# A change to a kernel

A Trainium2 kernel in raw Bass for eight cores. Each change is traced through the code before it is run; then its result is given, and at the end why.

## The inputs

From the reference program:

~~~python
D_MODEL = 1024
BATCH = 1
SEQ = 1024
DEPTH = 2
N_MIXERS = 4
HEAD_DIM = 64
N_HEADS = D_MODEL // HEAD_DIM
D_FF = 4 * D_MODEL
Q_BLOCK = 128
ROPE_THETA = 500000.0
ROT_DIM = HEAD_DIM // 4
RMS_EPS = 1e-6
NEG_INF = -1e30
FORCE_SCORE = 1e9
POOL_WINDOWS = (2, 4, 8, 16)
POOL_GROUP = D_MODEL // len(POOL_WINDOWS)
CONV_WIDTH = 3
NSA_KV_HEADS = 4
NSA_GROUP = N_HEADS // NSA_KV_HEADS
CMP_BLOCK = 32
CMP_STRIDE = 16
SLC_BLOCK = 64
SLC_TOPK = 16
WIN = 512
CMP_HIDDEN = 256
kernel_name = "hybrid_fox_pool_conv_nsa_trunk"
~~~

The reference program's inputs, by name, type and shape, before any split over the cores:

~~~text
x: float32 [1, 1024, 1024]
positions: int32 [1024]
l0_norm_mix: float32 [1024]
l0_fox_w_qkv: float32 [1024, 3072]
l0_fox_w_f: float32 [1024, 16]
l0_fox_b_f: float32 [16]
l0_fox_w_o: float32 [1024, 1024]
l0_norm_mlp: float32 [1024]
l0_mlp_w1: float32 [1024, 4096]
l0_mlp_w2: float32 [4096, 1024]
l1_norm_mix: float32 [1024]
l1_pool_w: float32 [4, 256, 256]
l1_pool_scale: float32 [1024]
l1_norm_mlp: float32 [1024]
l1_mlp_w1: float32 [1024, 4096]
l1_mlp_w2: float32 [4096, 1024]
l2_norm_mix: float32 [1024]
l2_conv_w_in: float32 [1024, 3072]
l2_conv_w: float32 [3, 1024]
l2_conv_w_out: float32 [1024, 1024]
l2_norm_mlp: float32 [1024]
l2_mlp_w1: float32 [1024, 4096]
l2_mlp_w2: float32 [4096, 1024]
l3_norm_mix: float32 [1024]
l3_nsa_w_in: float32 [1024, 2608]
l3_nsa_cmp_pe_k: float32 [32, 64]
l3_nsa_cmp_w1_k: float32 [2048, 256]
l3_nsa_cmp_w2_k: float32 [256, 64]
l3_nsa_cmp_pe_v: float32 [32, 64]
l3_nsa_cmp_w1_v: float32 [2048, 256]
l3_nsa_cmp_w2_v: float32 [256, 64]
l3_nsa_w_o: float32 [1024, 1024]
l3_norm_mlp: float32 [1024]
l3_mlp_w1: float32 [1024, 4096]
l3_mlp_w2: float32 [4096, 1024]
final_norm: float32 [1024]
~~~

## The kernel

This version passes the check below. Parts that the changes do not touch are left out, as marked.

~~~python
from contextlib import ExitStack
import itertools
import numpy as np
import concourse.bass as bass
from concourse import mybir
F32 = mybir.dt.float32
F32R = mybir.dt.float32r
ACT = mybir.ActivationFunctionType
ALU = mybir.AluOpType
CORES = 8
T = 1024
D = 1024
P = 128
KD = D // P
HEADS = 16
HD = 64
PAIRS = HEADS // 2
FF = 4096
NF = FF // P
WINDOWS = (2, 4, 8, 16)
HALO = max(WINDOWS)
OWN = T // CORES
QN = OWN + HALO
Q2 = 2 * QN
FIRST_Q = T - QN
NT = T // P
HALF = 512
VQ = 256
VG = VQ + HEADS
V0_ORDER = (4, 5, 6, 7, 0, 1, 2, 3)
X_PIECES = [(0, HALF, HALF + 2 * P), (0, HALF + 2 * P, T), (0, 0, HALF)] + [(k, 0, T) for k in range(1, KD)]
FIRST_PIECES = len(X_PIECES) - KD + 1
SCALE = HD ** -0.5
EPS = 1e-6
NEG = -1e30
KB = 1024
ARENA = 206 * KB
RING_A, RING_B = 4, 16
SQ_BUFS = 3
STAT_BEHIND = 0
SPLIT_AHEAD = 14
STAT_AT = 14
O_EARLY = 2
O_AHEAD = 5
O_LAST = 4
GROUP = HALF // P
STACK = (slice(0, HALO), slice(32, 32 + HALO), slice(64, 64 + HALO))
STACKED = STACK[2].stop
GROUPS = NF // GROUP
FIRST_GROUPS = 3
KPAIRS = KD // 2
POOL_AT = 6
POOL_EARLY = 1
POOL_BEFORE_STAT = 2
WINDOWS_AHEAD = 4
IDLE_FIRST, IDLE_ROW, IDLE_POOL = 2, 2, 1
FIRST_LIMIT = 8
FIRST_AHEAD = 2
UP1_AHEAD = 15
TAIL_AHEAD = 8
def unit_order():
    order = [("k", 0), ("q", 0)]
    for p in range(PAIRS - 1):
        order += [("q", p + 1), ("k", p + 1)]
        if p in (2, 4):
            order += [("v", p // 2, 0), ("v", p // 2, 1)]
    order += [("v", 3, 0), ("v", 3, 1)]
    order += [("o", j) for j in range(KD)]
    order += [("up0", f) for f in range(NF)]
    for j in range(KD):
        order += [("dn0", j, part) for part in range(NF // KD)]
        if j == POOL_AT:
            order.append(("pool", 0))
    order.append(("pool", 1))
    order += [("up1", c, kk) for kk in range(KPAIRS) for c in range(FIRST_GROUPS)]
    for c in range(FIRST_GROUPS, GROUPS):
        order += [("up1", c, kk) for kk in range(KPAIRS)]
        if c > FIRST_GROUPS:
            order += [("dn1", (c - FIRST_GROUPS - 1) * GROUP + i) for i in range(GROUP)]
    order += [("dn1", f) for f in range((GROUPS - FIRST_GROUPS - 1) * GROUP, NF)]
    return order
UNITS = unit_order()
U = {name: n for n, name in enumerate(UNITS)}
FIRST_B = U["o", 0]
PLAIN = ("o",)
SPLITS = list(itertools.accumulate(int(name[0] not in PLAIN) for name in UNITS))
UP1_ORDER = [name for name in UNITS if name[0] == "up1"]
def build(nc, weights, w_vg, x_t, x_own, b_f, gains, pool_scale, key_cols, mask, tri_in, ident_in, band_in, band_halo_in,
          gain_out, out):
    ctx = ExitStack()
    with ctx:
        def sem(name):
            return ctx.enter_context(nc.semaphore(name))
        base = (nc.sbuf_base + 31) // 32 * 32
        ctx.enter_context(nc.sbuf_tensor("arena", [P, ARENA // 4], F32))
        def at(name, shape, dt, off):
            return nc.alloc_sbuf_tensor_at(name, shape, dt, offset=base + off)
# ... lines 98 to 100 left out
        gain_sb = at("gains", [P, 4 * KD], F32, 3840)
# ... lines 102 to 110 left out
        xr = at("residual", [P, KD * QN], F32, 7 * KB)
        sq_r = at("residual_squares", [P, KD * QN], F32, 7 * KB + 4608)
        GT = NT * HEADS
# ... lines 114 to 117 left out
        XG = 16 * KB
        xg = at("x_gain_parts", [P, 2 * KD * T], F32R, XG)
        VK = 80 * KB
# ... lines 121 to 124 left out
        RA = 112 * KB
        LP = 144 * KB
# ... lines 127 to 132 left out
        OT = 180 * KB
        o_sb = at("attn_out", [P, PAIRS * QN], F32, OT)
        HT = 189 * KB
        q_sb = [at(f"queries{i}", [P, QN], F32, HT + 576 * i) for i in range(2)]
        SC = HT + 4608
# ... lines 138 to 141 left out
        q_half = at("q_half", [P, QN], F32, SC + 8640)
        diag = at("rstd_diagonals", [P, 2 * P], F32, SC)
        idle_in = at("idle_operand", [P, HALF], F32, SC + 1024)
        h_t = at("h_parts", [P, KD * Q2], F32R, HT)
        g_t = at("pool_in_parts", [P, KD * Q2], F32R, OT)
        hid = at("hidden_parts", [P, NF * Q2], F32R, LP)
        z_hi, z_lo = (at(n, [P, D], F32R, HT + 4 * KB * i) for i, n in enumerate(("pool_z_hi", "pool_z_lo")))
        m_t = at("mlp1_in_parts", [P, KD * 2 * OWN], F32R, LP)
        band_hi, band_lo = (at(n, [P, len(WINDOWS) * OWN], F32R, LP + 8 * KB + 2 * KB * i) for i, n in enumerate(
# ... lines 151 to 155 left out
        x_nat = at("x_nat", [P, D], F32, HT)
        y_nat = at("y_nat", [P, D], F32, HT + 4 * KB)
        S2 = 198 * KB
        half_sb = [at(f"half_sb{i}", [P, 2 * QN], F32, S2 + 1152 * i) for i in range(2)]
        act_sb = [at(f"act_sb{i}", [P, 2 * QN], F32, S2 + 2304 + 1152 * i) for i in range(3)]
        both_sb = at("down_halves", [P, 2 * QN], F32, S2)
        z_stack = [at(f"pool_z_halo_parts{g}", [STACKED, 2 * P], F32R, off) for g, off in enumerate(
            (S2 + 1152, S2 + 3200, S2 + 6400, 1536))]
        y_sq = at("y_squares", [P, HALF], F32, S2)
        st_row = at("rstd_own_row", [P, QN], F32, S2 + 5760)
        st_ms = at("own_mean_square", [P, QN], F32, 1536)
        def ring_slot(n, off):
            return (at(f"w_raw{n}", [P, 1024], F32, off), at(f"w_lo{n}", [P, 1024], F32R, off),
                    at(f"w_hi{n}", [P, 1024], F32R, off + 4 * KB))
# ... lines 170 to 174 left out
        slot_q0 = ring_slot("q0", LP + 18432)
        def slot_of(u):
            if u == 1:
                return slot_q0
            return ring_a[(u + RING_A - 1) % RING_A] if u < FIRST_B else ring_b[(u - FIRST_B) % RING_B]
        ps = ctx.enter_context(nc.psum_tensor("acc", [P, 8 * HALF], F32))
        def bank(b, n=HALF):
            return ps[:, b * HALF:b * HALF + n]
# ... lines 183 to 190 left out
        w_hi, w_lo, dn0_used, up1_used, dn1_used = (sem(n) for n in ("w_hi", "w_lo", "dn0_used", "up1_used", "dn1_used"))
# ... lines 192 to 205 left out
        pv_full, o_done = sem("pv_full"), sem("o_done")
        o_full, dn0_full, z_full = sem("o_full"), sem("dn0_full"), sem("z_full")
        x1_step, x2_step, x3_done = sem("x1_step"), sem("x2_step"), sem("x3_done")
        h_hi, h_lo, g_hi, g_lo, m_hi, m_lo = (sem(n) for n in ("h_hi", "h_lo", "g_hi", "g_lo", "m_hi", "m_lo"))
        sq1_step, sq2_done, sq2_added, sq3_done = (sem(n) for n in ("sq1_step", "sq2_done", "sq2_added", "sq3_done"))
        o_stat, dn0_stat, pool_stat = sem("o_stat"), sem("dn0_stat"), sem("pool_stat")
        inv1_step, inv3_step = sem("inv1_step"), sem("inv3_step")
        up_full, up_half, up_sum, up_relu, up_sq, hid_hi, hid_lo = (sem(n) for n in (
            "up_full", "up_half", "up_sum", "up_relu", "up_sq", "hid_hi", "hid_lo"))
        stacks_zeroed = sem("stacks_zeroed")
        z_hi_done, z_lo_done, z_twice_done, band_hi_done, band_lo_done, pooled = (sem(n) for n in (
            "z_hi_done", "z_lo_done", "z_twice_done", "band_hi_done", "band_lo_done", "pooled"))
# ... lines 218 to 229 left out
        PROJ = {name: n for n, name in enumerate(proj)}
        K1_BANK, COL_BANK = 7, 3
        LATER_V_BANKS = (4, 5, 0, 1, 2, 3, 4, 5)
        V_PAIR = {1: 2, 2: 4, 3: PAIRS - 1}
# ... lines 234 to 241 left out
        def proj_bank(n):
            return proj_banks[n]
        PV_BANKS, SUM_BANKS = [6] * (PAIRS - 1) + [4], [6] * (PAIRS - 1) + [5]
        def score_psum(t, half):
            return bank(t // 2 % 2 * 2 + half)[:, t % 2 * QN:(t % 2 + 1) * QN]
        def sum_psum(p):
            return bank(SUM_BANKS[p])[:, QN:Q2]
        O_BANKS, DN0_BANKS = tuple(range(KD)), (6, 7)
        O_STAT_BANK, DN0_STAT_BANKS, POOL_STAT_BANK = 7, (4, 5), 5
        def z_psum(g):
            return bank(g)[:, 0:2 * P], bank(g)[0:HALO, 2 * P:4 * P]
        def pooled_psum(j):
            return bank(4 + j % 4, P)
        BAND_HALVES = [slice(i * 2 * OWN, (i + 1) * 2 * OWN) for i in range(2)]
        SS = VG + 16
        def xr_cols(j, first=0):
            return slice(j * QN + first, (j + 1) * QN)
        def tokens3(a, n, j0, j1, c0, c1):
            return a[:, :].rearrange("p (k n) -> p k n", n=n)[:, j0:j1, c0:c1]
        def up_banks(i):
            v = ps[:, 2 * (i % 3) * HALF:(2 * (i % 3) + 2) * HALF].rearrange("p (b n) -> p b n", n=HALF)
            return v[:, :, 0:QN], v[:, :, QN:Q2]
        def used(u):
            name = UNITS[u]
            what = name[0]
            if what in "vkq":
                last = {"v": ("v", name[1], NT - 1), "k": ("k", name[1], 1), "q": name}[what]
                return proj_full, PROJ[last] + 1
            if what == "o":
                return o_full, name[1] + 1
            if what == "up0":
                return up_full, name[1] // 2 + 1
            if what == "dn0":
                parts = NF // KD - 1
                return (dn0_used, parts * name[1] + name[2] + 1) if name[2] < parts else (dn0_full, name[1] + 1)
            if what == "pool":
                return z_full, 2 * name[1] + 2
            if what == "up1":
                return up1_used, UP1_ORDER.index(name) + 1
            return dn1_used, name[1] + 1
        def split_limits():
# ... lines 283 to 286 left out
            limits["dn0", KD - 1] = limits["dn0", KD - 2]
            for j in range(KD):
                limits["pool", j] = limits["dn0", KD - 1] + max(0, j - WINDOWS_AHEAD + 1)
            for i in range(NF // 2):
                limits["up0", i, 0] = U["up0", 2 * i] + min(5 + i, SPLIT_AHEAD)
                limits["up0", i, 1] = U["up0", 2 * i] + 1 + min(5 + i, SPLIT_AHEAD)
            limits["first"] = U["up1", FIRST_GROUPS - 1, KPAIRS - 1] + FIRST_LIMIT
            limits["up1", FIRST_GROUPS - 1] = limits["first"] + FIRST_AHEAD
            for c in range(FIRST_GROUPS, GROUPS):
# ... lines 296 to 301 left out
        LIMIT = split_limits()
        @block.sync
        def _(sp):
# ... lines 305 to 346 left out
            for u in range(RING_A, len(UNITS)):
                load_unit(u)
                if u == RING_A + 1:
                    sp.wait_ge(ncol_done, 1)
                    sp.dma_start(xr[:, :], x_own).then_inc(xr_s, 16)
                if u == U["up1", FIRST_GROUPS, 0]:
                    sp.wait_ge(dn0_full, KD)
# ... lines 354 to 360 left out
        def _(gp):
            gp.memset(ones[:, :], 1.0).then_inc(consts_ready, 1)
            gp.memset(idle_in[:, :], 1.0).then_inc(idle_ready, 1)
            gp.memset(gate_e[:, 0:HEADS], 0.0).then_inc(e_zeroed, 1)
            for p in range(PAIRS):
                gp.wait_ge(max_step, 3 * p + 3)
                gp.partition_all_reduce(max_all[:, :], max_tmp[p % 2][:, 0:Q2], P, bass.bass_isa.ReduceOp.max).then_inc(max_done, 1)
            n = KD * QN
            gp.wait_ge(x1_step, KD)
            gp.wait_ge(up_full, 4)
            gp.tensor_tensor(sq_r[:, :], xr[:, :], xr[:, :], ALU.mult).then_inc(sq1_step, 1)
            for step in range(3):
                n //= 2
                gp.wait_ge(sq1_step, step + 1)
                gp.tensor_tensor(sq_r[:, 0:n], sq_r[:, 0:n], sq_r[:, n:2 * n], ALU.add).then_inc(sq1_step, 1)
            gp.wait_ge(hid_lo, NF // 2)
            gp.wait_ge(inv1_step, 2)
            for g in range(len(WINDOWS)):
                gp.memset(z_stack[g][:, :].bitcast(F32), 0.0).then_inc(stacks_zeroed, 1)
            for j in range(1, KD - 1):
                if j == 1:
                    gp.wait_ge(sq2_done, 1)
                else:
                    gp.wait_ge(sq2_added, j - 1)
                gp.wait_ge(sq2_done, j + 1)
                gp.tensor_tensor(sq_r[:, 0:QN], sq_r[:, 0:QN], sq_r[:, j * QN:(j + 1) * QN], ALU.add).then_inc(sq2_added, 1)
            gp.wait_ge(dn0_full, KD)
            gp.memset(band_stack[:, :].bitcast(F32), 0.0).then_inc(stacks_zeroed, 1)
        def split_wait(eng, u):
            if u < FIRST_B:
                eng.wait_ge(w_in_a[(u + RING_A - 1) % RING_A], 16 * (u // RING_A + 1))
            else:
                b = u - FIRST_B
                eng.wait_ge(w_in_b[b % RING_B], 16 * (b // RING_B + 1))
        @block.scalar
        def _(act):
            split_at = [0]
            def split_until(n):
                for u in range(split_at[0], min(n, len(UNITS))):
                    split_at[0] = u + 1
                    if UNITS[u][0] in PLAIN:
                        continue
                    raw, _, hi = slot_of(u)
                    split_wait(act, u)
                    act.activation(hi[:, :], raw[:, :], ACT.Copy).then_inc(w_hi, 1)
            def root(i, n, ms, rt):
                act.wait_ge(ms_done, i + 1)
                act.activation(rt[:, 0:n], ms[:, 0:n], ACT.Sqrt).then_inc(rt_done, 1)
            def v_part(q, t):
                n = PROJ["v", q, t]
                act.wait_ge(proj_full, n + 1)
                if q == 0:
                    act.wait_ge(gate_step, 1 if t >= 4 else 2)
                elif t == 0:
                    act.wait_ge(pv_full, 2 * q)
                act.activation(v_sb[:, t * VQ:(t + 1) * VQ], bank(proj_bank(n), VQ), ACT.Copy,
                               scale=rstd_col[:, t:t + 1]).then_inc(v_done, 1)
            def k_part(p, c):
                n = PROJ["k", p, c]
                act.wait_ge(proj_full, n + 1)
                act.activation(k_sb[:, c * HALF:(c + 1) * HALF], bank(proj_bank(n)), ACT.Copy).then_inc(k_done, 1)
            def q_halves(p):
                n = PROJ["q", p]
                act.wait_ge(proj_full, n + 1)
                if p:
                    act.wait_ge(q_step, 2 * p - 1)
                act.activation(q_half[:, :], ps[:, proj_bank(n) * HALF + QN:proj_bank(n) * HALF + Q2], ACT.Copy).then_inc(q_half_done, 1)
# ... lines 428 to 462 left out
            def logits(p, t):
                act.wait_ge(s_full, NT // 2 * p + t // 2 + 1)
                for half in range(2):
                    act.activation(logit[p % 2][:, t * Q2 + half * QN:t * Q2 + (half + 1) * QN], score_psum(t, half), ACT.Identity,
                                   bias=ncol[:, t * HEADS + 2 * p + half:t * HEADS + 2 * p + half + 1],
                                   scale=key_scale[:, t:t + 1]).then_inc(s_used, 1)
            def probs(p, h):
                act.wait_ge(sub_done, 2 * p + h + 1)
                c = slice(h * NT * Q2 // 2, (h + 1) * NT * Q2 // 2)
                act.activation(logit[p % 2][:, c], logit[p % 2][:, c], ACT.Exp).then_inc(exp_done, 1)
# ... lines 473 to 525 left out
            for j in range(KD):
                split_until(LIMIT["o", j])
                act.wait_ge(x1_step, j + 1)
                act.activation(h_t[:, j * Q2:j * Q2 + QN], xr[:, xr_cols(j)], ACT.Copy, scale=gain_sb[:, KD + j:KD + j + 1]).then_inc(h_hi, 1)
            def hid_part(i):
                act.wait_ge(up_sq, i + 1)
                act.activation(tokens3(hid, Q2, 2 * i, 2 * i + 2, 0, QN), act_sb[i % 3][:, :].rearrange("p (b n) -> p b n", n=QN),
                               ACT.Copy).then_inc(hid_hi, 1)
            act.activation(fin[:, 6:7], ones[:, 0:1], ACT.Sqrt).then_inc(consts_ready, 1)
            for i in range(NF // 2):
                a = act_sb[i % 3]
                act.wait_ge(up_full, i + 1)
                if i >= 2:
                    act.wait_ge(up_sum, i - 1)
                act.activation(half_sb[i % 2][:, :].rearrange("p (b n) -> p b n", n=QN), up_banks(i)[1], ACT.Copy).then_inc(up_half, 1)
                if i:
                    hid_part(i - 1)
                split_until(LIMIT["up0", i, 0])
                act.wait_ge(up_sum, i + 1)
                act.activation(a[:, :], a[:, :], ACT.Relu).then_inc(up_relu, 1)
                split_until(LIMIT["up0", i, 1])
                act.wait_ge(up_relu, i + 1)
                act.activation(a[:, :], a[:, :], ACT.Square).then_inc(up_sq, 1)
            hid_part(NF // 2 - 1)
            def z_part(g):
                act.wait_ge(z_full, g + 1)
                act.wait_ge(stacks_zeroed, len(WINDOWS))
                own, halo = z_psum(g)
                act.activation(z_stack[g][STACK[0], :], halo, ACT.Copy).then_inc(z_hi_done, 1)
                act.activation(z_hi[:, g * 2 * P:(g + 1) * 2 * P], own, ACT.Copy).then_inc(z_hi_done, 1)
                act.wait_ge(z_hi_done, 2 * g + 1)
                act.activation(z_stack[g][STACK[2], :], z_stack[g][STACK[0], :].bitcast(F32), ACT.Copy).then_inc(z_twice_done, 1)
            for j in range(KD):
                act.wait_ge(x2_step, 3 * j + 3)
                act.activation(sq_r[:, j * QN:(j + 1) * QN], xr[:, xr_cols(j)], ACT.Square).then_inc(sq2_done, 1)
                act.activation(g_t[:, j * Q2:j * Q2 + QN], xr[:, xr_cols(j)], ACT.Copy,
                               scale=gain_sb[:, 2 * KD + j:2 * KD + j + 1]).then_inc(g_hi, 1)
                if j == POOL_AT:
                    for g in range(POOL_EARLY):
# ... lines 565 to 572 left out
            for c in BAND_HALVES:
                act.activation(band_hi[:, c], band[:, c], ACT.Copy, scale=pool_rstd[:, 0:1]).then_inc(band_hi_done, 1)
                if c.start == 0:
                    act.wait_ge(stacks_zeroed, len(WINDOWS) + 1)
                    for r in STACK[0:2]:
                        act.activation(band_stack[r, :], band_halo[:, :], ACT.Copy, scale=pool_rstd[0:HALO, 1:2]).then_inc(band_hi_done, 1)
            for g in range(POOL_BEFORE_STAT, len(WINDOWS)):
                z_part(g)
            for j in range(KD):
                act.wait_ge(x3_done, j + 1)
                act.activation(m_t[:, j * 2 * OWN:j * 2 * OWN + OWN], xr[:, xr_cols(j, HALO)], ACT.Copy,
                               scale=gain_sb[:, 3 * KD + j:3 * KD + j + 1]).then_inc(m_hi, 1)
                act.activation(sq_r[:, j * OWN:(j + 1) * OWN], xr[:, xr_cols(j, HALO)], ACT.Square).then_inc(sq3_done, 1)
                split_until(LIMIT["pool", j])
            split_until(LIMIT["first"])
            for b in range(2):
                act.wait_ge(nat_full, b + 1)
                act.activation(x_nat[:, b * HALF:(b + 1) * HALF], bank(4 + b), ACT.Copy).then_inc(nat_done, 1)
            def positive(c):
                act.wait_ge(up1_used, UP1_ORDER.index(("up1", c, KPAIRS - 1)) + 1)
                if c >= 3:
                    act.wait_ge(turned, c - 2)
                act.activation(hid_nat[c % 3][:, :], bank(c % 4), ACT.Relu).then_inc(relu1, 1)
                act.wait_ge(relu1, c + 1)
                act.activation(hid_nat[c % 3][:, :], hid_nat[c % 3][:, :], ACT.Square).then_inc(sq1, 1)
            def hid1_part(c):
                act.wait_ge(turned, c + 1)
                if c >= 3:
                    act.wait_ge(dn1_used, GROUP * (c - 2))
                act.activation(tokens3(hid1[c % 3], 2 * OWN, 0, GROUP, 0, OWN), bank(4 + c % 2).rearrange("p (i n) -> p i n", n=OWN),
                               ACT.Copy).then_inc(hid1_hi, 1)
# ... lines 604 to 624 left out
        def _(dve):
            split_at = [0]
            def split_until(n):
                for u in range(split_at[0], min(n, len(UNITS))):
                    split_at[0] = u + 1
                    if UNITS[u][0] in PLAIN:
                        continue
                    raw, lo, hi = slot_of(u)
                    dve.wait_ge(w_hi, SPLITS[u])
                    dve.tensor_tensor(lo[:, :], raw[:, :], hi[:, :].bitcast(F32), ALU.subtract).then_inc(w_lo, 1)
# ... lines 635 to 647 left out
            def q_scaled(p):
                dve.wait_ge(q_half_done, p + 1)
                dve.tensor_tensor(q_sb[p % 2][:, :], bank(proj_bank(PROJ["q", p]), QN), q_half[:, :], ALU.add).then_inc(q_step, 1)
                dve.wait_ge(q_step, 2 * p + 1)
                if p == 0:
                    dve.wait_ge(row_done, 1)
                dve.tensor_tensor(q_sb[p % 2][:, :], q_sb[p % 2][:, :], rstd_row[:, :], ALU.mult).then_inc(q_step, 1)
            def squares_sum(k):
                if k >= 2:
                    dve.wait_ge(sq_added, k - 1)
                dve.wait_ge(sq_done, k + 1)
                dve.tensor_tensor(sq_sum[:, :], (sq_x[0] if k == 1 else sq_sum)[:, :], sq_x[k % SQ_BUFS][:, :], ALU.add).then_inc(sq_added, 1)
# ... lines 660 to 676 left out
            def gate_rows(t0, t1):
                dve.tensor_tensor(g3(gate_z)[:, t0:t1], ps[:, :].rearrange("p (t n) -> p t n", n=HALF)[:, t0:t1, VQ:VG],
                                  rstd_col[:, t0:t1].unsqueeze(2).broadcast_to([P, t1 - t0, HEADS]), ALU.mult).then_inc(gate_step, 1)
# ... lines 680 to 710 left out
            def inverse_sums(p):
                dve.wait_ge(sum_full, p + 1)
                if p:
                    dve.wait_ge(o_done, p)
                dve.reciprocal(row_inv[:, :], sum_psum(p)).then_inc(inv_done, 1)
            def attn_out(p):
                dve.wait_ge(inv_done, p + 1)
                dve.wait_ge(pv_full, p + 1)
                dve.tensor_tensor(o_sb[:, p * QN:(p + 1) * QN], bank(PV_BANKS[p], QN), row_inv[:, :], ALU.mult).then_inc(o_done, 1)
# ... lines 720 to 734 left out
            def shifted(p, h):
                dve.wait_ge(max_done, p + 1)
                v = logit[p % 2][:, :].rearrange("p (t n) -> p t n", n=Q2)[:, h * NT // 2:(h + 1) * NT // 2, :]
                dve.tensor_tensor(v, v, max_all[:, :].unsqueeze(1).broadcast_to([P, NT // 2, Q2]),
                                  ALU.subtract).then_inc(sub_done, 1)
            def sums(p):
                n = NT * Q2
                dve.wait_ge(exp_done, 2 * p + 2)
                if p:
                    dve.wait_ge(sum_full, p)
                for step in range(3):
                    n //= 2
                    if step:
                        dve.wait_ge(sum_step, 3 * p + step)
                    a = logit[p % 2] if step == 0 else sum_tmp
                    dve.tensor_tensor(sum_tmp[:, 0:n], a[:, 0:n], a[:, n:2 * n], ALU.add).then_inc(sum_step, 1)
# ... lines 751 to 788 left out
            for j in range(KD):
                x = xr[:, xr_cols(j)]
                dve.wait_ge(o_full, j + 1)
                dve.tensor_tensor(x, bank(O_BANKS[j], QN), x, ALU.add).then_inc(x1_step, 1)
                split_until(LIMIT["o", j])
                dve.wait_ge(h_hi, j + 1)
                dve.scalar_tensor_tensor(h_t[:, j * Q2 + QN:(j + 1) * Q2], x, gain_sb[:, KD + j:KD + j + 1],
                                         h_t[:, j * Q2:j * Q2 + QN].bitcast(F32), ALU.mult, ALU.subtract).then_inc(h_lo, 1)
            def hid_part(i):
                dve.wait_ge(hid_hi, i + 1)
                dve.tensor_tensor(tokens3(hid, Q2, 2 * i, 2 * i + 2, QN, Q2), act_sb[i % 3][:, :].rearrange("p (b n) -> p b n", n=QN),
                                  tokens3(hid, Q2, 2 * i, 2 * i + 2, 0, QN).bitcast(F32), ALU.subtract).then_inc(hid_lo, 1)
            for i in range(NF // 2):
                dve.wait_ge(up_half, i + 1)
                if i >= 3:
                    dve.wait_ge(hid_lo, i - 2)
                dve.tensor_tensor(act_sb[i % 3][:, :].rearrange("p (b n) -> p b n", n=QN), up_banks(i)[0],
                                  half_sb[i % 2][:, :].rearrange("p (b n) -> p b n", n=QN), ALU.add).then_inc(up_sum, 1)
                split_until(LIMIT["up0", i, 0])
                if i:
                    hid_part(i - 1)
                split_until(LIMIT["up0", i, 1])
                if i == STAT_AT // 2 + 2:
                    dve.wait_ge(o_stat, 1)
                    dve.tensor_scalar(st_ms[:, :], bank(O_STAT_BANK, QN), 1.0 / D, EPS, ALU.mult, ALU.add).then_inc(inv1_step, 1)
                    dve.wait_ge(inv1_step, 1)
                    dve.reciprocal(st_row[:, :], st_ms[:, :]).then_inc(inv1_step, 1)
            hid_part(NF // 2 - 1)
            def z_part(g):
                own, halo = z_psum(g)
                c = slice(g * 2 * P, (g + 1) * 2 * P)
                dve.wait_ge(z_hi_done, 2 * g + 2)
                dve.tensor_tensor(z_lo[:, c], own, z_hi[:, c].bitcast(F32), ALU.subtract).then_inc(z_lo_done, 1)
                dve.tensor_tensor(z_stack[g][STACK[1], :], halo, z_stack[g][STACK[0], :].bitcast(F32), ALU.subtract).then_inc(z_lo_done, 1)
            dve.wait_ge(inv1_step, 2)
            for j in range(KD):
                x = xr[:, xr_cols(j)]
                dve.wait_ge(dn0_full, j + 1)
                dve.tensor_tensor(both_sb[:, :].rearrange("p (b n) -> p b n", n=QN),
                                  bank(DN0_BANKS[j % 2], Q2).rearrange("p (b n) -> p b n", n=QN),
                                  st_row[:, :].unsqueeze(1).broadcast_to([P, 2, QN]), ALU.mult).then_inc(x2_step, 1)
                for half in range(2):
                    dve.wait_ge(x2_step, 3 * j + 1 + half)
                    dve.tensor_tensor(x, both_sb[:, half * QN:(half + 1) * QN], x, ALU.add).then_inc(x2_step, 1)
                dve.wait_ge(g_hi, j + 1)
                dve.scalar_tensor_tensor(g_t[:, j * Q2 + QN:(j + 1) * Q2], x, gain_sb[:, 2 * KD + j:2 * KD + j + 1],
                                         g_t[:, j * Q2:j * Q2 + QN].bitcast(F32), ALU.mult, ALU.subtract).then_inc(g_lo, 1)
                if j == POOL_AT:
                    for g in range(POOL_EARLY):
# ... lines 838 to 842 left out
            for i, c in enumerate(BAND_HALVES):
                dve.wait_ge(band_hi_done, 1 if i == 0 else 4)
                dve.scalar_tensor_tensor(band_lo[:, c], band[:, c], pool_rstd[:, 0:1], band_hi[:, c].bitcast(F32), ALU.mult,
                                         ALU.subtract).then_inc(band_lo_done, 1)
                if i == 0:
                    dve.wait_ge(band_hi_done, 2)
                    dve.scalar_tensor_tensor(band_stack[STACK[2], :], band_halo[:, :], pool_rstd[0:HALO, 1:2],
                                             band_stack[STACK[0], :].bitcast(F32), ALU.mult, ALU.subtract).then_inc(band_lo_done, 1)
            def m_part(j):
                dve.wait_ge(m_hi, j + 1)
                dve.scalar_tensor_tensor(m_t[:, j * 2 * OWN + OWN:(j + 1) * 2 * OWN], xr[:, xr_cols(j, HALO)],
                                         gain_sb[:, 3 * KD + j:3 * KD + j + 1], m_t[:, j * 2 * OWN:j * 2 * OWN + OWN].bitcast(F32),
                                         ALU.mult, ALU.subtract).then_inc(m_lo, 1)
            dve.wait_ge(pscale_s, 16)
            for j in range(KD):
                x = xr[:, xr_cols(j, HALO)]
                dve.wait_ge(pooled, j + 1)
                dve.scalar_tensor_tensor(x, pooled_psum(j), pscale_sb[:, j:j + 1], x, ALU.mult, ALU.add).then_inc(x3_done, 1)
                if POOL_EARLY + j + 1 < len(WINDOWS):
                    z_part(POOL_EARLY + j + 1)
# ... lines 863 to 866 left out
            def hid1_part(c):
                dve.wait_ge(hid1_hi, c + 1)
                h = hid1[c % 3]
                dve.tensor_tensor(tokens3(h, 2 * OWN, 0, GROUP, OWN, 2 * OWN), bank(4 + c % 2).rearrange("p (i n) -> p i n", n=OWN),
                                  tokens3(h, 2 * OWN, 0, GROUP, 0, OWN).bitcast(F32), ALU.subtract).then_inc(hid1_lo, 1)
# ... lines 872 to 910 left out
        def _(pe):
            xg_hi_t = lambda k, c0, n: xg[:, k * T + c0:k * T + c0 + n]
            xg_lo_t = lambda k, c0, n: xg[:, (KD + k) * T + c0:(KD + k) * T + c0 + n]
            def bank_free(n):
                if proj_bank(n) < 4:
                    pe.wait_ge(s_used, 2 * NT * (V_PAIR[proj[n][1]] + 1) - 4 * (proj_bank(n) < 2))
                    return
                name = proj[max(m for m in range(n) if proj_bank(m) == proj_bank(n))]
                pe.wait_ge(*{"v": lambda: (v_done, NT * name[1] + (V0_ORDER.index(name[2]) if name[1] == 0 else name[2]) + 1),
                             "k": lambda: (k_done, 2 * name[1] + name[2] + 1),
                             "q": lambda: (q_step, 2 * name[1] + 1)}[name[0]]())
# ... lines 922 to 936 left out
            def values(q, t):
                for k in range(KD):
                    value_step(q, t, k)
# ... lines 940 to 953 left out
            def keys(p, c):
                for k in range(KD):
                    key_step(p, c, k)
# ... lines 957 to 973 left out
            def sums(p):
                pe.wait_ge(sum_step, 3 * p + 3)
                if SUM_BANKS[p] in PV_BANKS[:p]:
                    pe.wait_ge(o_done, p)
                if p == PAIRS - 1:
                    pe.wait_ge(v_done, NT * (PAIRS // 2))
                for half in range(2):
                    mm = pe.matmul(sum_psum(p)[half * HD:(half + 1) * HD, :], ones[:, 0:HD], sum_tmp[:, half * QN:(half + 1) * QN],
                                   start=True, stop=True)
                mm.then_inc(sum_full, 1)
# ... lines 984 to 1006 left out
            def weighted_values(p):
# ... lines 1008 to 1012 left out
                for t in range(NT):
                    pe.wait_ge(v_done, NT * (p // 2) + t + 1 if p > 1 else NT)
                    if t % 4 == 0:
                        pe.wait_ge(exp_done, 2 * p + t // 4 + 1)
                    for half in range(2):
                        c, q = t * VQ + p % 2 * P + half * HD, t * Q2 + half * QN
                        mm = pe.matmul(out_v[half * HD:(half + 1) * HD, :], v_sb[:, c:c + HD], logit[p % 2][:, q:q + QN],
                                       start=(t == 0), stop=(t == NT - 1))
                mm.then_inc(pv_full, 1)
            def token_step(dst, w, lo, hi, src, k, first, last):
                wide = lambda: pe.matmul(dst[:, 0:Q2], hi[:, w], src[:, k * Q2:(k + 1) * Q2], start=first, stop=last)
                if first:
                    wide()
                mm = pe.matmul(dst[:, 0:QN], lo[:, w], src[:, k * Q2:k * Q2 + QN], start=False, stop=False)
                return mm if first else wide()
            def idle(b, n, src):
                for _ in range(n):
                    pe.matmul(bank(b), ones[:, :], src[:, :], start=True, stop=True)
# ... lines 1031 to 1034 left out
                def first_row(tiles):
                    pe.wait_ge(vg_hi_done, 1)
                    pe.wait_ge(xg_hi, n + 1)
                    for t in tiles:
                        pe.matmul(bank(t, VG), xg_hi_t(0, t * P, P), vg_hi[:, 0:VG], start=True, stop=False)
                    pe.wait_ge(xg_lo, n + 1)
                    for t in tiles:
                        pe.matmul(bank(t, VG), xg_lo_t(0, t * P, P), vg_hi[:, 0:VG], start=False, stop=False)
                    pe.wait_ge(vg_lo_done, 1)
                    for t in tiles:
                        pe.matmul(bank(t, VG), xg_hi_t(0, t * P, P), vg_lo[:, 0:VG], start=False, stop=False)
# ... lines 1046 to 1098 left out
            def attn_product(j, k):
                u = U["o", j]
                if k == 0:
                    split_wait(pe, u)
                if j == 0 or k == PAIRS - 1:
                    pe.wait_ge(o_done, k + 1)
                mm = pe.matmul(bank(O_BANKS[j], QN), slot_of(u)[0][:, k * P:(k + 1) * P], o_sb[:, k * QN:(k + 1) * QN],
                               start=(k == 0), stop=(k == PAIRS - 1))
                if k == PAIRS - 1:
                    mm.then_inc(o_full, 1)
# ... lines 1109 to 1116 left out
            def up(f, k):
                i, half = divmod(f, 2)
                u = U["up0", f]
                _, lo, hi = slot_of(u)
                if k == 0:
                    pe.wait_ge(w_lo, SPLITS[u])
                    if half == 0 and i >= 3:
                        pe.wait_ge(up_sum, i - 2)
                if f == 0:
                    pe.wait_ge(h_lo, max(k + 1, 2))
                mm = token_step(bank(2 * (i % 3) + half), slice(k * P, (k + 1) * P), lo, hi, h_t, k, k == 0, k == KD - 1)
                if half and k == KD - 1:
                    mm.then_inc(up_full, 1)
            for k in range(KD):
                up(0, k)
# ... lines 1132 to 1138 left out
            def pool_product(g):
                u = U["pool", g // 2]
                _, lo, hi = slot_of(u)
                pe.wait_ge(w_lo, SPLITS[u])
                pe.wait_ge(g_lo, 2 * g + 2)
                pe.wait_ge(up_sum, NF // 2)
                for out_z, first, last in zip(z_psum(g), (HALO, 0), (QN, HALO)):
                    for kt in range(2):
                        x = (2 * g + kt) * Q2
# ... lines 1148 to 1153 left out
            def pool_windows(j):
# ... lines 1155 to 1161 left out
                pe.wait_ge(band_hi_done, 3)
                pe.wait_ge(band_lo_done, 2 if g < 2 else 3)
                if j >= 4:
                    pe.wait_ge(x3_done, j - 3)
# ... lines 1166 to 1169 left out
            pe.wait_ge(inv1_step, 1)
            for j in range(KD):
                if j >= 2:
                    pe.wait_ge(x2_step, 3 * (j - 2) + 1)
                for part in range(NF // KD):
                    u = U["dn0", j, part]
                    _, lo, hi = slot_of(u)
                    pe.wait_ge(w_lo, SPLITS[u])
                    for kk in range(KD):
                        k = part * KD + kk
                        if j == 0 and k % 2 == 0:
                            pe.wait_ge(hid_lo, k // 2 + 1)
                        mm = token_step(bank(DN0_BANKS[j % 2]), slice(kk * P, (kk + 1) * P), lo, hi, hid, k, k == 0, k == NF - 1)
                    mm.then_inc(*((dn0_used, 1) if part < NF // KD - 1 else (dn0_full, 1)))
                if j == POOL_AT:
                    for g in range(POOL_EARLY):
                        pool_product(g)
            def stat(first, last, start):
                for i, c in enumerate((HALO, 0)):
                    mm = pe.matmul(bank(DN0_STAT_BANKS[i], 1), sq_r[:, first + c:first + c + P], ones[:, 0:1], start=start, stop=last)
                mm.then_inc(dn0_stat, 1)
# ... lines 1191 to 1198 left out
            def up_group(c, k):
                u = U["up1", c, k // 2]
                _, lo, hi = slot_of(u)
                if k % 2 == 0:
                    pe.wait_ge(w_lo, SPLITS[u])
                if k == 0 and c >= 4:
                    pe.wait_ge(relu1, c - 3)
# ... lines 1206 to 1212 left out
            def turn(c):
                pe.wait_ge(sq1, c + 1)
                if c >= 2:
                    pe.wait_ge(hid1_lo, c - 1)
                else:
                    pe.wait_ge(nat_done, c + 1)
                if c == 1:
                    pe.wait_ge(inv3_step, 1)
                for i in range(GROUP):
                    mm = pe.transpose(bank(4 + c % 2)[:, i * P:(i + 1) * P], hid_nat[c % 3][:, i * P:(i + 1) * P], ident[:, :])
                mm.then_inc(turned, 1)
# ... lines 1224 to 1281 left out
    first = (CORES - 1 - core) * OWN
# ... lines 1283 to 1296 left out
    def tiles(w, c0, n):
        return w.reshape(-1, P, w.shape[1])[:, :, c0:c0 + n].transpose(1, 0, 2).reshape(P, -1)
# ... lines 1299 to 1303 left out
        "up0": lambda f: tiles(w1_0, f * P, P),
        "dn0": lambda j, part: tiles(w2_0[part * D:(part + 1) * D], j * P, P),
# ... lines 1306 to 1310 left out
def kernel(**inputs):
# ... lines 1312 to 1326 left out
    for core in range(CORES):
# ... lines 1328 to 1339 left out
    args = [nc.dram_tensor(f"in_{n}", cores[0][n].shape, F32, kind="ExternalInput").ap() for n in names]
    args.append(nc.dram_tensor("out", (OWN, D), F32, kind="ExternalOutput").ap())
# ... lines 1342 to 1345 left out
~~~

## The check

Each version is built for the chip and then run in the instruction-level simulator with its race detector on. The run must end, and the outputs must be finite and agree with the reference within bounds. A version can fail by a data race, a semaphore race, a deadlock, NaN or inf, wrong values, a read of memory that it has not written, or a refusal by the build. The simulator fills memory that was never written with NaN and refuses most reads of bytes that still belong to an earlier tile. The race detector takes semaphore waits and drains, with what follows from them, as order. Queue order serves between TensorE's matmuls and transposes, except in the row-tile case below; on another engine it does not order a compute instruction's write after an earlier compute instruction's read, whatever the distance. It also counts as data races, when nothing orders them, two engines on one PSUM bank and 32-partition quadrant, reads included; two matmuls from different row tiles of one tiling mode into one bank and quadrant; and two Pool instructions in which different Q7 cores both read or both write the same 16 partitions, the cores being counted from each operand's start partition. A wait on an engine's compute instruction covers its earlier compute instructions. Most reads of SBUF or PSUM bytes last written under another tensor's name are refused, padding included.

## Change 1, to the kernel above

~~~diff
--- before.py
+++ after.py
@@ -82,7 +82,7 @@
 UNITS = unit_order()
 U = {name: n for n, name in enumerate(UNITS)}
 FIRST_B = U["o", 0]
-PLAIN = ("o",)
+PLAIN = ("o", "up0", "dn0")
 SPLITS = list(itertools.accumulate(int(name[0] not in PLAIN) for name in UNITS))
 UP1_ORDER = [name for name in UNITS if name[0] == "up1"]
 def build(nc, weights, w_vg, x_t, x_own, b_f, gains, pool_scale, key_cols, mask, tri_in, ident_in, band_in, band_halo_in,
@@ -142,9 +142,9 @@
         q_half = at("q_half", [P, QN], F32, SC + 8640)
         diag = at("rstd_diagonals", [P, 2 * P], F32, SC)
         idle_in = at("idle_operand", [P, HALF], F32, SC + 1024)
-        h_t = at("h_parts", [P, KD * Q2], F32R, HT)
+        h_t = at("mlp_in", [P, KD * QN], F32, HT)
         g_t = at("pool_in_parts", [P, KD * Q2], F32R, OT)
-        hid = at("hidden_parts", [P, NF * Q2], F32R, LP)
+        hid = at("hidden", [P, NF * QN], F32, LP)
         z_hi, z_lo = (at(n, [P, D], F32R, HT + 4 * KB * i) for i, n in enumerate(("pool_z_hi", "pool_z_lo")))
         m_t = at("mlp1_in_parts", [P, KD * 2 * OWN], F32R, LP)
         band_hi, band_lo = (at(n, [P, len(WINDOWS) * OWN], F32R, LP + 8 * KB + 2 * KB * i) for i, n in enumerate(
@@ -156,9 +156,8 @@
         x_nat = at("x_nat", [P, D], F32, HT)
         y_nat = at("y_nat", [P, D], F32, HT + 4 * KB)
         S2 = 198 * KB
-        half_sb = [at(f"half_sb{i}", [P, 2 * QN], F32, S2 + 1152 * i) for i in range(2)]
+        down_sb = at("down_scaled", [P, QN], F32, S2)
         act_sb = [at(f"act_sb{i}", [P, 2 * QN], F32, S2 + 2304 + 1152 * i) for i in range(3)]
-        both_sb = at("down_halves", [P, 2 * QN], F32, S2)
         z_stack = [at(f"pool_z_halo_parts{g}", [STACKED, 2 * P], F32R, off) for g, off in enumerate(
             (S2 + 1152, S2 + 3200, S2 + 6400, 1536))]
         y_sq = at("y_squares", [P, HALF], F32, S2)
@@ -206,12 +205,12 @@
         pv_full, o_done = sem("pv_full"), sem("o_done")
         o_full, dn0_full, z_full = sem("o_full"), sem("dn0_full"), sem("z_full")
         x1_step, x2_step, x3_done = sem("x1_step"), sem("x2_step"), sem("x3_done")
-        h_hi, h_lo, g_hi, g_lo, m_hi, m_lo = (sem(n) for n in ("h_hi", "h_lo", "g_hi", "g_lo", "m_hi", "m_lo"))
+        h_done, hid_done = sem("h_done"), sem("hid_done")
+        g_hi, g_lo, m_hi, m_lo = (sem(n) for n in ("g_hi", "g_lo", "m_hi", "m_lo"))
         sq1_step, sq2_done, sq2_added, sq3_done = (sem(n) for n in ("sq1_step", "sq2_done", "sq2_added", "sq3_done"))
         o_stat, dn0_stat, pool_stat = sem("o_stat"), sem("dn0_stat"), sem("pool_stat")
         inv1_step, inv3_step = sem("inv1_step"), sem("inv3_step")
-        up_full, up_half, up_sum, up_relu, up_sq, hid_hi, hid_lo = (sem(n) for n in (
-            "up_full", "up_half", "up_sum", "up_relu", "up_sq", "hid_hi", "hid_lo"))
+        up_full, up_relu = sem("up_full"), sem("up_relu")
         stacks_zeroed = sem("stacks_zeroed")
         z_hi_done, z_lo_done, z_twice_done, band_hi_done, band_lo_done, pooled = (sem(n) for n in (
             "z_hi_done", "z_lo_done", "z_twice_done", "band_hi_done", "band_lo_done", "pooled"))
@@ -260,7 +259,7 @@
             return a[:, :].rearrange("p (k n) -> p k n", n=n)[:, j0:j1, c0:c1]
         def up_banks(i):
             v = ps[:, 2 * (i % 3) * HALF:(2 * (i % 3) + 2) * HALF].rearrange("p (b n) -> p b n", n=HALF)
-            return v[:, :, 0:QN], v[:, :, QN:Q2]
+            return v[:, :, 0:QN]
         def used(u):
             name = UNITS[u]
             what = name[0]
@@ -287,9 +286,6 @@
             limits["dn0", KD - 1] = limits["dn0", KD - 2]
             for j in range(KD):
                 limits["pool", j] = limits["dn0", KD - 1] + max(0, j - WINDOWS_AHEAD + 1)
-            for i in range(NF // 2):
-                limits["up0", i, 0] = U["up0", 2 * i] + min(5 + i, SPLIT_AHEAD)
-                limits["up0", i, 1] = U["up0", 2 * i] + 1 + min(5 + i, SPLIT_AHEAD)
             limits["first"] = U["up1", FIRST_GROUPS - 1, KPAIRS - 1] + FIRST_LIMIT
             limits["up1", FIRST_GROUPS - 1] = limits["first"] + FIRST_AHEAD
             for c in range(FIRST_GROUPS, GROUPS):
@@ -373,7 +369,7 @@
                 n //= 2
                 gp.wait_ge(sq1_step, step + 1)
                 gp.tensor_tensor(sq_r[:, 0:n], sq_r[:, 0:n], sq_r[:, n:2 * n], ALU.add).then_inc(sq1_step, 1)
-            gp.wait_ge(hid_lo, NF // 2)
+            gp.wait_ge(hid_done, NF // 2)
             gp.wait_ge(inv1_step, 2)
             for g in range(len(WINDOWS)):
                 gp.memset(z_stack[g][:, :].bitcast(F32), 0.0).then_inc(stacks_zeroed, 1)
@@ -526,27 +522,13 @@
             for j in range(KD):
                 split_until(LIMIT["o", j])
                 act.wait_ge(x1_step, j + 1)
-                act.activation(h_t[:, j * Q2:j * Q2 + QN], xr[:, xr_cols(j)], ACT.Copy, scale=gain_sb[:, KD + j:KD + j + 1]).then_inc(h_hi, 1)
-            def hid_part(i):
-                act.wait_ge(up_sq, i + 1)
-                act.activation(tokens3(hid, Q2, 2 * i, 2 * i + 2, 0, QN), act_sb[i % 3][:, :].rearrange("p (b n) -> p b n", n=QN),
-                               ACT.Copy).then_inc(hid_hi, 1)
+                act.activation(h_t[:, j * QN:(j + 1) * QN], xr[:, xr_cols(j)], ACT.Copy, scale=gain_sb[:, KD + j:KD + j + 1]).then_inc(h_done, 1)
             act.activation(fin[:, 6:7], ones[:, 0:1], ACT.Sqrt).then_inc(consts_ready, 1)
             for i in range(NF // 2):
-                a = act_sb[i % 3]
                 act.wait_ge(up_full, i + 1)
-                if i >= 2:
-                    act.wait_ge(up_sum, i - 1)
-                act.activation(half_sb[i % 2][:, :].rearrange("p (b n) -> p b n", n=QN), up_banks(i)[1], ACT.Copy).then_inc(up_half, 1)
-                if i:
-                    hid_part(i - 1)
-                split_until(LIMIT["up0", i, 0])
-                act.wait_ge(up_sum, i + 1)
-                act.activation(a[:, :], a[:, :], ACT.Relu).then_inc(up_relu, 1)
-                split_until(LIMIT["up0", i, 1])
-                act.wait_ge(up_relu, i + 1)
-                act.activation(a[:, :], a[:, :], ACT.Square).then_inc(up_sq, 1)
-            hid_part(NF // 2 - 1)
+                if i >= 3:
+                    act.wait_ge(hid_done, i - 2)
+                act.activation(act_sb[i % 3][:, :].rearrange("p (b n) -> p b n", n=QN), up_banks(i), ACT.Relu).then_inc(up_relu, 1)
             def z_part(g):
                 act.wait_ge(z_full, g + 1)
                 act.wait_ge(stacks_zeroed, len(WINDOWS))
@@ -556,7 +538,7 @@
                 act.wait_ge(z_hi_done, 2 * g + 1)
                 act.activation(z_stack[g][STACK[2], :], z_stack[g][STACK[0], :].bitcast(F32), ACT.Copy).then_inc(z_twice_done, 1)
             for j in range(KD):
-                act.wait_ge(x2_step, 3 * j + 3)
+                act.wait_ge(x2_step, 2 * j + 2)
                 act.activation(sq_r[:, j * QN:(j + 1) * QN], xr[:, xr_cols(j)], ACT.Square).then_inc(sq2_done, 1)
                 act.activation(g_t[:, j * Q2:j * Q2 + QN], xr[:, xr_cols(j)], ACT.Copy,
                                scale=gain_sb[:, 2 * KD + j:2 * KD + j + 1]).then_inc(g_hi, 1)
@@ -791,29 +773,15 @@
                 dve.wait_ge(o_full, j + 1)
                 dve.tensor_tensor(x, bank(O_BANKS[j], QN), x, ALU.add).then_inc(x1_step, 1)
                 split_until(LIMIT["o", j])
-                dve.wait_ge(h_hi, j + 1)
-                dve.scalar_tensor_tensor(h_t[:, j * Q2 + QN:(j + 1) * Q2], x, gain_sb[:, KD + j:KD + j + 1],
-                                         h_t[:, j * Q2:j * Q2 + QN].bitcast(F32), ALU.mult, ALU.subtract).then_inc(h_lo, 1)
-            def hid_part(i):
-                dve.wait_ge(hid_hi, i + 1)
-                dve.tensor_tensor(tokens3(hid, Q2, 2 * i, 2 * i + 2, QN, Q2), act_sb[i % 3][:, :].rearrange("p (b n) -> p b n", n=QN),
-                                  tokens3(hid, Q2, 2 * i, 2 * i + 2, 0, QN).bitcast(F32), ALU.subtract).then_inc(hid_lo, 1)
             for i in range(NF // 2):
-                dve.wait_ge(up_half, i + 1)
-                if i >= 3:
-                    dve.wait_ge(hid_lo, i - 2)
-                dve.tensor_tensor(act_sb[i % 3][:, :].rearrange("p (b n) -> p b n", n=QN), up_banks(i)[0],
-                                  half_sb[i % 2][:, :].rearrange("p (b n) -> p b n", n=QN), ALU.add).then_inc(up_sum, 1)
-                split_until(LIMIT["up0", i, 0])
-                if i:
-                    hid_part(i - 1)
-                split_until(LIMIT["up0", i, 1])
+                a = act_sb[i % 3]
+                dve.wait_ge(up_relu, i + 1)
+                dve.tensor_tensor(hid[:, 2 * i * QN:(2 * i + 2) * QN], a[:, :], a[:, :], ALU.mult).then_inc(hid_done, 1)
                 if i == STAT_AT // 2 + 2:
                     dve.wait_ge(o_stat, 1)
                     dve.tensor_scalar(st_ms[:, :], bank(O_STAT_BANK, QN), 1.0 / D, EPS, ALU.mult, ALU.add).then_inc(inv1_step, 1)
                     dve.wait_ge(inv1_step, 1)
                     dve.reciprocal(st_row[:, :], st_ms[:, :]).then_inc(inv1_step, 1)
-            hid_part(NF // 2 - 1)
             def z_part(g):
                 own, halo = z_psum(g)
                 c = slice(g * 2 * P, (g + 1) * 2 * P)
@@ -824,12 +792,9 @@
             for j in range(KD):
                 x = xr[:, xr_cols(j)]
                 dve.wait_ge(dn0_full, j + 1)
-                dve.tensor_tensor(both_sb[:, :].rearrange("p (b n) -> p b n", n=QN),
-                                  bank(DN0_BANKS[j % 2], Q2).rearrange("p (b n) -> p b n", n=QN),
-                                  st_row[:, :].unsqueeze(1).broadcast_to([P, 2, QN]), ALU.mult).then_inc(x2_step, 1)
-                for half in range(2):
-                    dve.wait_ge(x2_step, 3 * j + 1 + half)
-                    dve.tensor_tensor(x, both_sb[:, half * QN:(half + 1) * QN], x, ALU.add).then_inc(x2_step, 1)
+                dve.tensor_tensor(down_sb[:, :], bank(DN0_BANKS[j % 2], QN), st_row[:, :], ALU.mult).then_inc(x2_step, 1)
+                dve.wait_ge(x2_step, 2 * j + 1)
+                dve.tensor_tensor(x, down_sb[:, :], x, ALU.add).then_inc(x2_step, 1)
                 dve.wait_ge(g_hi, j + 1)
                 dve.scalar_tensor_tensor(g_t[:, j * Q2 + QN:(j + 1) * Q2], x, gain_sb[:, 2 * KD + j:2 * KD + j + 1],
                                          g_t[:, j * Q2:j * Q2 + QN].bitcast(F32), ALU.mult, ALU.subtract).then_inc(g_lo, 1)
@@ -1019,12 +984,6 @@
                         mm = pe.matmul(out_v[half * HD:(half + 1) * HD, :], v_sb[:, c:c + HD], logit[p % 2][:, q:q + QN],
                                        start=(t == 0), stop=(t == NT - 1))
                 mm.then_inc(pv_full, 1)
-            def token_step(dst, w, lo, hi, src, k, first, last):
-                wide = lambda: pe.matmul(dst[:, 0:Q2], hi[:, w], src[:, k * Q2:(k + 1) * Q2], start=first, stop=last)
-                if first:
-                    wide()
-                mm = pe.matmul(dst[:, 0:QN], lo[:, w], src[:, k * Q2:k * Q2 + QN], start=False, stop=False)
-                return mm if first else wide()
             def idle(b, n, src):
                 for _ in range(n):
                     pe.matmul(bank(b), ones[:, :], src[:, :], start=True, stop=True)
@@ -1117,14 +1076,14 @@
             def up(f, k):
                 i, half = divmod(f, 2)
                 u = U["up0", f]
-                _, lo, hi = slot_of(u)
                 if k == 0:
-                    pe.wait_ge(w_lo, SPLITS[u])
+                    split_wait(pe, u)
                     if half == 0 and i >= 3:
-                        pe.wait_ge(up_sum, i - 2)
+                        pe.wait_ge(up_relu, i - 2)
                 if f == 0:
-                    pe.wait_ge(h_lo, max(k + 1, 2))
-                mm = token_step(bank(2 * (i % 3) + half), slice(k * P, (k + 1) * P), lo, hi, h_t, k, k == 0, k == KD - 1)
+                    pe.wait_ge(h_done, max(k + 1, 2))
+                mm = pe.matmul(bank(2 * (i % 3) + half, QN), slot_of(u)[0][:, k * P:(k + 1) * P], h_t[:, k * QN:(k + 1) * QN],
+                               start=(k == 0), stop=(k == KD - 1))
                 if half and k == KD - 1:
                     mm.then_inc(up_full, 1)
             for k in range(KD):
@@ -1141,7 +1100,7 @@
                 _, lo, hi = slot_of(u)
                 pe.wait_ge(w_lo, SPLITS[u])
                 pe.wait_ge(g_lo, 2 * g + 2)
-                pe.wait_ge(up_sum, NF // 2)
+                pe.wait_ge(hid_done, NF // 2)
                 for out_z, first, last in zip(z_psum(g), (HALO, 0), (QN, HALO)):
                     for kt in range(2):
                         x = (2 * g + kt) * Q2
@@ -1170,16 +1129,16 @@
             pe.wait_ge(inv1_step, 1)
             for j in range(KD):
                 if j >= 2:
-                    pe.wait_ge(x2_step, 3 * (j - 2) + 1)
+                    pe.wait_ge(x2_step, 2 * (j - 2) + 1)
                 for part in range(NF // KD):
                     u = U["dn0", j, part]
-                    _, lo, hi = slot_of(u)
-                    pe.wait_ge(w_lo, SPLITS[u])
+                    split_wait(pe, u)
                     for kk in range(KD):
                         k = part * KD + kk
                         if j == 0 and k % 2 == 0:
-                            pe.wait_ge(hid_lo, k // 2 + 1)
-                        mm = token_step(bank(DN0_BANKS[j % 2]), slice(kk * P, (kk + 1) * P), lo, hi, hid, k, k == 0, k == NF - 1)
+                            pe.wait_ge(hid_done, k // 2 + 1)
+                        mm = pe.matmul(bank(DN0_BANKS[j % 2], QN), slot_of(u)[0][:, kk * P:(kk + 1) * P], hid[:, k * QN:(k + 1) * QN],
+                                       start=(k == 0), stop=(k == NF - 1))
                     mm.then_inc(*((dn0_used, 1) if part < NF // KD - 1 else (dn0_full, 1)))
                 if j == POOL_AT:
                     for g in range(POOL_EARLY):
~~~

### Trace

1. Hunks in order.
- `PLAIN` gains "up0" and "dn0", so `SPLITS` stops counting those 64 units.
- `h_t` becomes F32 `[P, KD*QN]` at HT, and `hid` becomes F32 `[P, NF*QN]` at LP.
- `half_sb` and `both_sb` go; `down_sb` (576 B) sits at S2.
- `h_done`, `hid_done` and `up_relu` replace the hi/lo and up_* chain. `up_banks` returns one view.
- The `up0` limits go, and GpSimd waits on `hid_done`.
- ACT: one write to `h_t` per j, and one Relu from PSUM per i. Its x2_step target is 2j+2.
- DVE: one square into `hid` per i, and two x2 steps per j.
- PE: `token_step` goes. `up` and dn0 use one F32 matmul from raw slots with `split_wait`; bank waits become up_relu, hid_done and 2(j-2)+1.

2. Split counting. ACT and DVE both `continue` on PLAIN units, and ACT increments w_hi once per remaining unit. The first B unit split is pool 0, at b = 8+32+28 = 68, slot 4. DVE waits `w_hi, SPLITS[u]`, and PE `w_lo, SPLITS[u]`, from the same list. Counts agree.

3. Raw weights. `w_raw` and `w_lo` share `off`; could PE read bytes last written as w_lo? For plain units DVE writes no lo, and the load rewrites all 1024 columns under w_raw. up0 f=0 is b=8: `split_wait` asks w_in_b[8] >= 16. f=8 is b=16, slot 0, asking 32. dn0 (0,0) is b=40, slot 8, asking 48. dn0 (7,3) comes after pool 0, so b=72, slot 8, asking 80. Each is the (b//16+1)-th load of its slot, under the right name.

4. Slot reuse. `used` gives up_full f//2+1 for up0, incremented on the last matmul of the odd half. For dn0 (j, part<3) it gives dn0_used 3j+part+1, and for part 3 dn0_full j+1. PE executes `split_wait` at k==0 of every f and at every part, before those increments, so a slot's next DMA increment follows its previous wait. `load_unit` is partly left out; the printed `used` keeps the needed counts. No semaphore race is visible.

5. Split progress. With the up0 limits gone, is pool 0 split before PE needs it? The last removed limit was U["up0",30]+1+14 = U["up0",0]+45, exclusive. Units 32 to 44 of that span are dn0, so it never reached pool. Pool relied on the dn0 limits already; their lines 283-286 are left out but unaltered. No new cycle follows from the printed code.

6. `h_t`. QN = 144, so the size is 8*144*4 = 4608 B, exactly HT to SC. Before `up(0,0)`, PE waits h_done >= 2; k=4 waits 5, k=7 waits 8. ACT increments after `x1_step, j+1`, so h_done 2 also proves DVE has read O banks 0 and 1, which f=0 and f=1 overwrite. By f=2 all eight were seen. ACT's write over `q_sb` follows DVE's x1_step, which follows PE's o_full.

7. Up pipeline. At i=0 ACT waits up_full 1, reads banks 0 and 1 and writes act_sb[0]. DVE waits up_relu 1 and writes hid columns 0:288. At i=3 ACT waits hid_done 1, so act_sb[0] has been read; PE at f=6 waits up_relu 1, so banks 0 and 1 have been read. At i=8 the targets are hid_done 6 and up_relu 6, closing i=5 with the same buffer and bank pair. At i=15 both are 13, closing i=12. DVE no longer touches these banks, so ACT and PE are the only pair and alternate by semaphore.

8. First DVE write of `hid`. It spans 32*144*4 = 18432 B at LP, over attention data. Its up_relu wait covers ACT's earlier work, and up_full behind it covers PE's earlier reads. DVE's own `sums` waited sum_step after reading the logits. The overwrite is ordered.

9. `act_sb` memory. The buffers span S2+2304 to S2+5760; `q_half` at SC+8640 is S2+4032, inside them. ACT's Relu follows up_full, hence h_done, hence x1_step, after DVE's q_half reads. z_stack[1] at S2+3200 overlaps act_sb, but GpSimd waits `hid_done, NF // 2` first, after the last DVE read. st_row starts at S2+5760, just past act_sb[2].

10. Operand legality. The Relu reads two PSUM banks and writes SBUF; the DVE square has two SBUF inputs from the same start partition. The x2 multiply has one PSUM input plus `st_row`, respecting the PSUM page of the Trainium skill: at most one tensor input from PSUM. Both matmul operands are F32, as in attn_product, and 144 columns fit a bank.

11. dn0. For j=0 PE waits hid_done k//2+1 at even k: k=0 needs 1, k=16 needs 9, k=30 needs 16. `hid[:, k*QN:(k+1)*QN]` matches DVE's two-tile write. start is at k==0 and stop at k==31. Bank 7 at j=1 was read by DVE for st_ms, and `inv1_step, 1` stands before the loop.

12. x2 counts. j=0 gives steps 1 and 2; j=7 gives 15 and 16. PE at j=2 waits 1, at j=7 waits 11, which is the multiply of j=5, the last reader of bank 7. ACT waits 2j+2, after the add. Does the next `down_sb` write race with the previous add's read on DVE? `dve.wait_ge(g_hi, j + 1)` stands between, and g_hi follows ACT's wait for x2_step 2j+2. It closes.

13. Residual writes. The first x2 add writes xr, which ACT read for h_t and GpSimd for squares. dn0_full follows PE's h_done 8, and DVE waited o_stat, downstream of sq1_step. ACT's new sq_r writes follow x2_step and so also the old stat's reads.

14. Pool. `pool_product(0)` writes bank 0 after `hid_done, 16`, which implies up_relu 16, so ACT has finished every up bank. Later stat banks 4 and 5 are covered too. z_hi and z_lo over HT follow z_full, behind all PE reads of h_t.

15. Values. relu(u)^2 is kept, and `st_row` is still the reciprocal of mean square plus EPS, applied after down. Plain F32 products replace hi/lo sums, so accuracy should not fall.

16. Weighing. No fault was met. The riskiest new access is ACT's direct overwrite of `act_sb[i % 3]` while DVE squares it, closed by `act.wait_ge(hid_done, i - 2)`; the PSUM side is closed by `pe.wait_ge(up_relu, i - 2)`. What remains is a possible leftover use of a removed name or old x2_step count in unprinted lines. The forecast is a pass.

Verdict before the run: it passes the check (chance of passing: 88 in 100).

### Result

The version passed the check. It also gave the right result on a Trainium2 chip.

## Why change 1 passed

A near version failed with a data race:

~~~text
PsumBankConflict: PSUM bank conflict (core 0): PE WRITE(acc) and the earlier DVE READ(acc) both use PSUM bank 1, partitions 0-31, and nothing orders them: the earlier instruction is DVE instruction #183 and engine PE is only synchronized with DVE instructions through #182.
Prior Instruction I-1829 : DVE TensorTensor wait:S[o_full]>=2 out=[dt.float32@residual_62_set+144:[[1152, 128], [1, 144]]] in=[dt.float32@acc_set+512:[[4096, 128], [1, 144]], dt.float32@residual_62_set+144:[[1152, 128], [1, 144]]] op=AluOpType.add  update:S[x1_step]++1
[cut]
~~~

From that version to this one:

~~~diff
--- before.py
+++ after.py
@@ -1082,5 +1082,5 @@
                         pe.wait_ge(up_relu, i - 2)
                 if f == 0:
-                    pe.wait_ge(h_done, k + 1)
+                    pe.wait_ge(h_done, max(k + 1, 2))
                 mm = pe.matmul(bank(2 * (i % 3) + half, QN), slot_of(u)[0][:, k * P:(k + 1) * P], h_t[:, k * QN:(k + 1) * QN],
                                start=(k == 0), stop=(k == KD - 1))
~~~

The tightest place is the hand-over of PSUM banks 0 and 1 from the attention output to the first up products. DVE reads both in `dve.tensor_tensor(x, bank(O_BANKS[j], QN), x, ALU.add)`. PE rewrites bank 0 for `f` = 0 and bank 1 for `f` = 1.

The only printed wait that covers this is `pe.wait_ge(h_done, max(k + 1, 2))`. An `h_done` of 2 means that ACT passed `act.wait_ge(x1_step, j + 1)` with j = 1, so DVE's read of bank 1 is complete.

The near version waited `k + 1`, which is 1 at k = 0. That proves only the j = 0 addition. The message fits: PE was synchronized with DVE through #182, and #183, the addition waiting `o_full` >= 2 that reads `acc_set+512`, was unordered with PE's write to bank 1. The writer is not named. It is likely the `f` = 1 product at k = 0, issued inside the k loop whose next lines are left out. Were `f` = 1 issued only after all of `f` = 0, `h_done` would already be 8.

The deciding rule is in the message and the check's terms. The Trainium skill's PSUM page also has an engine read and a TensorE write on one bank and quadrant collide. The passing kernel's `pe.wait_ge(h_lo, max(k + 1, 2))` gave the same protection. The near version was not run on a chip.

The trace in hindsight. The forecast was right. Step 6 decided it: "h_done 2 also proves DVE has read O banks 0 and 1", which is what the near run confirms. It did not say that bank 1 may be written during the `f` = 0 loop, and step 16 named `act_sb` as the riskiest access instead. 

Step 13's claim that `o_stat` is "downstream of sq1_step" rested on left-out lines. Step 5 leaned on unprinted dn0 limits, and step 4 on a partly unprinted `load_unit`. The pass settles these for the checker, together with step 16's doubt about leftover names or counts. Step 15's view of accuracy was a judgement; both runs gave correct values.

To carry over. When a wait for operands also guards the reuse of PSUM banks, check its first trips against every bank the interleaved products write, not only the operand slice. A floor such as `max(k + 1, 2)` may be the only order with the previous reader.
